# A change to a kernel

A Trainium2 kernel in Tile for eight cores. Each change is traced through the code before it is run; then its result is given, and at the end why.

## The inputs

From the reference program:

~~~python
D_MODEL = 1024
BATCH = 1
SEQ = 512
DEPTH = 1
D_A = 1024
CONV_A = 3
D_B = 1024
CONV_B = 31
D_C = 1024
N_HEADS_C = 8
HEAD_C = D_C // N_HEADS_C
CHUNK = 128
N_BRANCH = 3
SPLITS = (D_A, 2 * D_A, 3 * D_A, 3 * D_A + D_B, 3 * D_A + 2 * D_B, 3 * D_A + 2 * D_B + 2 * D_C)
D_IN = 3 * D_A + 2 * D_B + 2 * D_C + N_BRANCH * D_MODEL
N_GROUPS_MOE = 4
EXPERTS_PER_GROUP = 8
N_EXPERTS = N_GROUPS_MOE * EXPERTS_PER_GROUP
TOP_K = 2
D_FF_EXPERT = 512
MOE_BLOCK = 128
RMS_EPS = 1e-6
LN_EPS = 1e-5
kernel_name = "hybrid_conv_gmlp_hmoe_encoder"
_drawn_inputs = setup_float32
def setup_float32(seed: int = 0) -> dict:
    key = jax.random.key(0)
    ks = jax.random.split(key, 26)
    def nrm(k, shape, scale):
        return jax.random.normal(k, shape, jnp.float32) * scale
    def gain(k, shape):
        return 1.0 + 0.02 * jax.random.normal(k, shape, jnp.float32)
    L, D = DEPTH, D_MODEL
    return {
        "x": nrm(ks[0], (BATCH, SEQ, D), 1.0),
        "norm_mix": gain(ks[1], (L, D)),
        "w_in": nrm(ks[2], (L, D, D_IN), D ** -0.5),
        "conv_a": nrm(ks[3], (L, CONV_A, D_A), CONV_A ** -0.5),
        "w_a_out": nrm(ks[4], (L, D_A, D), D_A ** -0.5),
        "conv_b": nrm(ks[5], (L, CONV_B, D_B), CONV_B ** -0.5),
        "ln_b_g": gain(ks[6], (L, D_B)),
        "ln_b_b": nrm(ks[7], (L, D_B), 0.02),
        "w_b_out": nrm(ks[8], (L, D_B, D), D_B ** -0.5),
        "ln_c_g": gain(ks[9], (L, D_C)),
        "ln_c_b": nrm(ks[10], (L, D_C), 0.02),
        "w_s": nrm(ks[11], (L, N_HEADS_C, CHUNK, CHUNK), CHUNK ** -0.5),
        "b_s": gain(ks[12], (L, N_HEADS_C, CHUNK)),
        "w_c_out": nrm(ks[13], (L, D_C, D), D_C ** -0.5),
        "w_o": nrm(ks[14], (L, D, D), D ** -0.5),
        "norm_ffn": gain(ks[15], (L, D)),
        "w_group": nrm(ks[16], (L, D, N_GROUPS_MOE), D ** -0.5),
        "b_group": nrm(ks[17], (L, N_GROUPS_MOE), 0.01),
        "w_router": nrm(ks[18], (L, D, N_EXPERTS), D ** -0.5),
        "b_router": nrm(ks[19], (L, N_EXPERTS), 0.01),
        "w1": nrm(ks[20], (L, N_EXPERTS, D, D_FF_EXPERT), D ** -0.5),
        "w3": nrm(ks[21], (L, N_EXPERTS, D, D_FF_EXPERT), D ** -0.5),
        "w2": nrm(ks[22], (L, N_EXPERTS, D_FF_EXPERT, D), D_FF_EXPERT ** -0.5),
        "norm_final": gain(ks[23], (D,)),
    }
def setup_float32(seed=0):
    import zlib
    import numpy as np
    out = dict(_drawn_inputs(seed))
    spreads = {}
    factors = {'ln_b_g': 14.351,
     'ln_b_b': 16.005,
     'ln_c_g': 17.052,
     'ln_c_b': 17.515,
     'b_s': 16.673,
     'b_group': 23.65,
     'b_router': 19.996,
     'norm_final': 8.436,
     'norm_ffn': 4.401}
    for name, (base, spread) in spreads.items():
        noise = np.random.default_rng([zlib.crc32(name.encode()), seed]).standard_normal(out[name].shape)
        drawn = base * np.exp(spread * noise) if base else spread * noise
        out[name] = __import__('jax').numpy.asarray(drawn.astype(out[name].dtype))
    for name, factor in factors.items():
        out[name] = (out[name] * factor).astype(out[name].dtype)
    return out
def setup_inputs():
    return {k: jnp.asarray(v).astype(jnp.bfloat16) for k, v in setup_float32(0).items()}
~~~

## The kernel

This version passes the check below.

~~~python
import concourse.bass as bass
import concourse.tile as tile
from concourse import mybir
DT = mybir.dt
F32, F32R, BF16, F16, U32 = DT.float32, DT.float32r, DT.bfloat16, DT.float16, DT.uint32
AF = mybir.ActivationFunctionType
ALU = mybir.AluOpType
AX = mybir.AxisListType
PSUM = bass.MemoryType.PSUM
GROUPS = [list(range(8))]
D = 1024
T = 512
FF = 512
NCH = 4
CORES = ("core_a", "core_b", "hbm")
def input_shard_spec():
    return {
        "conv_a": (None, None, CORES),
        "conv_b": (None, None, CORES),
        "w_a_out": (None, None, CORES),
        "w_b_out": (None, None, CORES),
        "w_c_out": (None, None, CORES),
        "w_o": (None, None, CORES),
        "ln_b_g": (None, CORES),
        "ln_b_b": (None, CORES),
        "ln_c_g": (None, CORES),
        "ln_c_b": (None, CORES),
        "w_s": (None, CORES, None, None),
        "b_s": (None, CORES, None),
        "w_group": (None, CORES, None),
        "w_router": (None, CORES, None),
    }
def kernel(tc, ins, outs):
    nc = tc.nc
    out = outs[0]
    pools = []
    def pool(**kw):
        p = tc.tile_pool(**kw)
        pools.append(p)
        return p.__enter__()
    const = pool(name="const", bufs=1)
    scr = pool(name="scr", bufs=1)
    ps = pool(name="ps", bufs=8, space=PSUM)
    dram = pool(name="dram", bufs=1, space=bass.MemoryType.DRAM)
    KB = 1024
    OFS = dict(xt=0, hs=8, ZC=0, ZA=8, ZB=16, hT=24, diag=40, LG=0, Y=0, OF=8, X2s=16, MT=24, X2=32,
               xe0=88, xe1=90, ye0=92, ye1=94)
    for i, n in enumerate(("v", "u", "val", "gate", "xa", "ca", "ba", "ga", "gc", "gb")):
        OFS["w_" + n] = 56 + 4 * i
    for g in (2, 3):
        for i, n in enumerate(("w1", "w3", "w2")):
            OFS[f"{n}_{g}"] = 40 + 24 * (g - 2) + 8 * i
    WOF = dict(v=0, val=2, sg=4, u=6, zc=2, zt=8, vn=10, gt=0, xa=4, t0=10, zn=2, sh=4, th=0, t_ga=12, t_gc=14,
               t_gb=16, macc=6, tmp=8, x2T=10, S=12, zp=18, tp=20.25, yc_in=22.5, ya_in=23.5, yb_in=24.5, m16=25.5,
               x2b=26.5, of=27.5, sa0=0, sa1=2, ac0=4, ac1=5, iota=28.5)
    wk = pool(name="wk", bufs=1)
    def wt(shape, dtype, name):
        return wk.tile(shape, dtype, name=name, offset=int(WOF[name] * KB))
    ov = pool(name="ov", bufs=1)
    def big(shape, dtype, name):
        return ov.tile(shape, dtype, name=name, offset=OFS[name] * KB)
    def bank(shape, dtype=F32):
        return ps.tile(shape, dtype, tag="bank", name="bank")
    pid = nc.sync.partition_id()
    pid_v = nc.vector.partition_id()
    ctx = nc.allow_non_contiguous_dma(reason="small per-channel vectors")
    ctx.__enter__()
    xt = big([128, NCH, D], BF16, "xt")
    xin = ins["x"][0].rearrange("(c p) d -> p c d", p=128)
    for c in range(NCH):
        nc.sync.dma_start(out=xt[:, c, :], in_=xin[:, c, :])
    def colvec(name, src, n=1):
        t = const.tile([128, n], BF16, name=name + "_b")
        nc.sync.dma_start(out=t[:], in_=src)
        f = const.tile([128, n], F32, name=name)
        nc.vector.tensor_copy(out=f[:], in_=t[:])
        return f
    gmix = colvec("gmix", ins["norm_mix"][0].rearrange("(k p) -> p k", p=128), 8)
    BL = dict(xa=0, ba=1, ca=2, val=3, gate=4, u=5, v=6, ga=7, gb=8, gc=9)
    ORDER = ["v", "u", "val", "gate", "xa", "ca", "ba", "ga", "gc", "gb"]
    w_in = ins["w_in"][0].rearrange("(k p) n -> p k n", p=128)
    wraw = {}
    wst = pool(name="wst", bufs=2)
    wr = {}
    for nme in ORDER:
        w = wst.tile([128, 8, 128], BF16, name="wraw", tag="wraw")
        nc.sync.dma_start(out=w[:], in_=w_in[:, :, bass.ds(pid * 128 + BL[nme] * 1024, 128)])
        r = big([128, 8, 128], F32R, "w_" + nme)
        nc.gpsimd.tensor_copy(out=r[:], in_=w[:])
        wr[nme] = r
        if nme == "gate":
            cb = colvec("cb", ins["conv_b"][0].rearrange("k c -> c k"), 31)
            ca_w = colvec("ca_w", ins["conv_a"][0].rearrange("k c -> c k"), 3)
            wsb = const.tile([128, 128], BF16, name="wsb")
            nc.sync.dma_start(out=wsb[:], in_=ins["w_s"][0, 0])
            lcg = colvec("lcg", ins["ln_c_g"].rearrange("o c -> c o"))
            lcb_row = const.tile([1, 128], BF16, name="lcb_row")
            nc.sync.dma_start(out=lcb_row[:], in_=ins["ln_c_b"][:, :])
            bs_row = const.tile([1, 128], BF16, name="bs_row")
            nc.sync.dma_start(out=bs_row[:], in_=ins["b_s"][0])
            lbg = colvec("lbg", ins["ln_b_g"].rearrange("o c -> c o"))
            lbb = colvec("lbb", ins["ln_b_b"].rearrange("o c -> c o"))
    xs = const.tile([128, NCH, 128], BF16, name="xs")
    nc.sync.dma_start(out=xs[:], in_=xin[:, :, bass.ds(pid * 128, 128)])
    wo = {}
    for nme in ("w_a_out", "w_c_out", "w_b_out", "w_o"):
        t = const.tile([128, 8, 128], BF16, name=nme)
        nc.sync.dma_start(out=t[:], in_=ins[nme][0].rearrange("(k p) n -> p k n", p=128))
        wo[nme] = t
    gffn = colvec("gffn", ins["norm_ffn"][0].rearrange("(k p) -> p k", p=128), 8)
    gffn_s = colvec("gffn_s", ins["norm_ffn"][0, bass.ds(pid * 128, 128)].rearrange("(p o) -> p o", o=1))
    wgr_b = const.tile([128, 36], BF16, name="wgr_b")
    nc.sync.dma_start(out=wgr_b[:, 0:4], in_=ins["w_group"][0])
    nc.sync.dma_start(out=wgr_b[:, 4:36], in_=ins["w_router"][0])
    bias_b = const.tile([128, 36], BF16, name="bias_b")
    nc.sync.dma_start(out=bias_b[:, 0:4], in_=ins["b_group"].to_broadcast((128, 4)) if False else ins["b_group"][0].partition_broadcast(128))
    nc.sync.dma_start(out=bias_b[:, 4:36], in_=ins["b_router"][0].partition_broadcast(128))
    gfin_b = const.tile([128, 512], BF16, name="gfin_b")
    for h in range(2):
        nc.sync.dma_start(out=gfin_b[h * 64:(h + 1) * 64, :],
                          in_=ins["norm_final"][h * 512:(h + 1) * 512].partition_broadcast(64))
    w1 = ins["w1"][0].rearrange("e (k p) f -> e p k f", p=128)
    w3 = ins["w3"][0].rearrange("e (k p) f -> e p k f", p=128)
    w2 = ins["w2"][0].rearrange("e (k p) f -> e p k f", p=128)
    W1, W3, W2 = [], [], []
    ew = pool(name="ew", bufs=1)
    def load_expert(g, after=None):
        et = (lambda s, n: ew.tile(s, BF16, name=n)) if g < 2 else (lambda s, n: big(s, BF16, n))
        a = et([128, 8, FF], f"w1_{g}")
        b = et([128, 8, FF], f"w3_{g}")
        c = et([128, 4, D], f"w2_{g}")
        if after is not None:
            for t in (a, b, c):
                nc.vector.tensor_copy(out=t[:, 0, 0:1], in_=after)
        nc.sync.dma_start(out=a[:], in_=w1[bass.ds(pid + 8 * g, 1)].rearrange("o p k f -> (o p) k f"))
        nc.sync.dma_start(out=b[:], in_=w3[bass.ds(pid + 8 * g, 1)].rearrange("o p k f -> (o p) k f"))
        nc.sync.dma_start(out=c[:], in_=w2[bass.ds(pid + 8 * g, 1)].rearrange("o p k f -> (o p) k f"))
        W1.append(a)
        W3.append(b)
        W2.append(c)
    identf = const.tile([128, 128], F32, name="identf")
    nc.gpsimd.memset(identf[:], 1.0)
    nc.gpsimd.affine_select(out=identf[:], in_=identf[:], pattern=[[-1, 128]], compare_op=ALU.is_equal,
                            fill=0.0, base=0, channel_multiplier=1)
    ident2 = const.tile([128, 128], BF16, name="ident2")
    nc.vector.tensor_scalar_mul(out=ident2[:], in0=identf[:], scalar1=2.0)
    identb = const.tile([128, 128], BF16, name="identb")
    nc.vector.tensor_copy(out=identb[:], in_=identf[:])
    onesb = const.tile([128, 128], BF16, name="onesb")
    nc.gpsimd.memset(onesb[:], 1.0)
    upper = const.tile([128, 128], BF16, name="upper")
    nc.gpsimd.affine_select(out=upper[:], in_=onesb[:], pattern=[[1, 128]], compare_op=ALU.is_gt,
                            fill=0.0, base=0, channel_multiplier=-1)
    iota = wt([128, 512], F16, "iota")
    nc.gpsimd.iota(out=iota[:], pattern=[[1, 512]], base=0, channel_multiplier=0,
                   allow_small_or_imprecise_dtypes=True)
    meta = const.tile([128, NCH, 3], F16, name="meta")
    nc.gpsimd.iota(out=meta[:, :, 0], pattern=[[128, NCH]], base=0, channel_multiplier=1,
                   allow_small_or_imprecise_dtypes=True)
    nc.gpsimd.memset(meta[:, :, 2], 1.0)
    ybuf = dram.tile([T, D], BF16, name="ybuf")
    zero = scr.tile([128, D], BF16, name="zero")
    nc.gpsimd.memset(zero[:], 0.0)
    nhalf = const.tile([128, NCH], F32, name="nhalf")
    nc.gpsimd.memset(nhalf[:], -0.5)
    def inv_sqrt(dst, src):
        nc.gpsimd.tensor_tensor(out=dst, in0=src, in1=nhalf[:, 0:src.shape[1]], op=ALU.pow)
    ss = const.tile([128, NCH], F32, name="ss")
    rs = const.tile([128, NCH], F32, name="rs")
    hs = big([128, NCH, D], F32, "hs")
    for c in range(NCH):
        junk = scr.tile([128, D], BF16, name="junk", tag="junk")
        nc.scalar.activation(out=junk[:], in_=xt[:, c, :], func=AF.Square, accum_out=ss[:, c:c + 1])
        nc.vector.tensor_scalar(out=rs[:, c:c + 1], in0=ss[:, c:c + 1], scalar1=1.0 / D, scalar2=1e-6,
                                op0=ALU.mult, op1=ALU.add)
        inv_sqrt(rs[:, c:c + 1], rs[:, c:c + 1])
        nc.vector.tensor_scalar_mul(out=hs[:, c, :], in0=xt[:, c, :], scalar1=rs[:, c:c + 1])
    hT = big([128, 8, T], F32R, "hT")
    for k in range(8):
        p = bank([128, T])
        for c in range(NCH):
            nc.tensor.transpose(p[:, c * 128:(c + 1) * 128], hs[:, c, k * 128:(k + 1) * 128], identf[:])
        if k % 2 == 0:
            nc.vector.tensor_scalar_mul(out=hT[:, k, :], in0=p[:], scalar1=gmix[:, k:k + 1])
        else:
            nc.scalar.activation(out=hT[:, k, :], in_=p[:], func=AF.Copy, scale=gmix[:, k:k + 1])
    diag = big([128, 31, 128], F32R, "diag")
    for k in range(31):
        nc.vector.tensor_scalar(out=diag[:, k, :], in0=identf[:], scalar1=cb[:, k:k + 1], scalar2=0.5,
                                op0=ALU.mult, op1=ALU.mult)
    wsT = const.tile([128, 128], F32R, name="wsT")
    p = bank([128, 128], BF16)
    nc.tensor.transpose(p[:], wsb[:], identb[:])
    nc.vector.tensor_copy(out=wsT[:], in_=p[:])
    wsTb = const.tile([128, 128], BF16, name="wsTb")
    nc.vector.tensor_copy(out=wsTb[:], in_=p[:])
    lcb_all = const.tile([128, 128], BF16, name="lcb_all")
    p = bank([128, 128])
    nc.tensor.matmul(p[:], lhsT=onesb[0:1, :], rhs=lcb_row[:], start=True, stop=True)
    nc.vector.tensor_copy(out=lcb_all[:], in_=p[:])
    rct = const.tile([128, 128], F32, name="rct")
    p = bank([128, 128])
    nc.tensor.matmul(p[:], lhsT=lcb_all[:], rhs=wsTb[:], start=True, stop=False)
    nc.tensor.matmul(p[:], lhsT=onesb[0:1, :], rhs=bs_row[:], start=False, stop=True)
    nc.vector.tensor_copy(out=rct[:], in_=p[:])
    hbg = const.tile([128, 1], F32, name="hbg")
    nc.vector.tensor_scalar_mul(out=hbg[:], in0=lbg[:], scalar1=0.5)
    hbb = const.tile([128, 1], F32, name="hbb")
    nc.vector.tensor_scalar_mul(out=hbb[:], in0=lbb[:], scalar1=0.5)
    gw = const.tile([128, 36], F32, name="gw")
    nc.vector.tensor_scalar_mul(out=gw[:], in0=wgr_b[:], scalar1=gffn_s[:])
    biasf = const.tile([128, 36], F32, name="biasf")
    nc.vector.tensor_copy(out=biasf[:], in_=bias_b[:])
    for c in range(NCH):
        nc.sync.dma_start(out=ybuf[c * 128:(c + 1) * 128, :], in_=zero[:])
    def proj(nme):
        p = bank([128, T])
        for k in range(8):
            nc.tensor.matmul(p[:], lhsT=wr[nme][:, k, :], rhs=hT[:, k, :], start=k == 0, stop=k == 7)
        return p
    def allgather(dst, src, pat):
        with tc.collective(replica_groups=GROUPS, shared_outs=[dst], sems=1) as cc:
            (recv,) = cc.sems
            inc = cc.remote_dma_broadcast_einops(dst, src, remote_sem=recv, repeat=pat)
            cc.wait_inc(recv, inc, acquire=[dst])
    def ln_stats(src3, nme):
        st = const.tile([128, 2 * NCH], F32, name=nme + "_st")
        sq = scr.tile([128, NCH, 128], F32, name="sq", tag="sq")
        nc.vector.tensor_reduce(out=st[:, 0:NCH], in_=src3, axis=AX.X, op=ALU.add)
        nc.scalar.activation(out=sq[:], in_=src3, func=AF.Square)
        nc.vector.tensor_reduce(out=st[:, NCH:], in_=sq[:], axis=AX.X, op=ALU.add)
        sa = const.tile([128, 8, 2 * NCH], F32, name=nme + "_sa")
        allgather(sa[:], st[:], "R p f -> S p R f")
        sm = const.tile([128, 2 * NCH], F32, name=nme + "_sm")
        nc.vector.tensor_reduce(out=sm[:], in_=sa[:].rearrange("p r f -> p f r"), axis=AX.X, op=ALU.add)
        mv = const.tile([128, 2 * NCH], F32, name=nme + "_mv")
        nc.vector.tensor_scalar_mul(out=mv[:], in0=sm[:], scalar1=1.0 / D)
        m2 = const.tile([128, NCH], F32, name=nme + "_m2")
        nc.vector.tensor_mul(out=m2[:], in0=mv[:, 0:NCH], in1=mv[:, 0:NCH])
        rstd = const.tile([128, NCH], F32, name=nme + "_rstd")
        nc.vector.tensor_sub(out=rstd[:], in0=mv[:, NCH:], in1=m2[:])
        nc.vector.tensor_scalar(out=rstd[:], in0=rstd[:], scalar1=0.0, scalar2=1e-5, op0=ALU.max, op1=ALU.add)
        inv_sqrt(rstd[:], rstd[:])
        return mv, rstd
    pv = bank([128, NCH, 128])
    for c in range(NCH):
        for k in range(8):
            nc.tensor.matmul(pv[:, c, :], lhsT=hT[:, k, c * 128:(c + 1) * 128], rhs=wr["v"][:, k, :],
                             start=k == 0, stop=k == 7)
    v = wt([128, NCH, 128], F32, "v")
    nc.scalar.activation(out=v[:], in_=pv[:], func=AF.Gelu_apprx_tanh)
    vm, vr = ln_stats(v[:], "lc")
    p = proj("val")
    val = wt([128, T], F32, "val")
    nc.vector.tensor_copy(out=val[:], in_=p[:])
    p = proj("gate")
    sg = wt([128, T], F32, "sg")
    nc.scalar.activation(out=sg[:], in_=p[:], func=AF.Tanh, scale=0.5)
    zp = wt([128, T + 32], F32R, "zp")
    nc.gpsimd.memset(zp[:, 0:16].bitcast(F32), 0.0)
    nc.gpsimd.memset(zp[:, 16 + T:].bitcast(F32), 0.0)
    nc.vector.scalar_tensor_tensor(out=zp[:, 16:16 + T], in0=sg[:], scalar=1.0, in1=val[:], op0=ALU.add, op1=ALU.mult)
    p = proj("u")
    u = wt([128, T], F32, "u")
    nc.scalar.activation(out=u[:], in_=p[:], func=AF.Gelu_apprx_tanh)
    pz = bank([128, T])
    for k in range(31):
        nc.tensor.matmul(pz[:], lhsT=diag[:, k, :], rhs=zp[:, 1 + k:1 + k + T], start=k == 0, stop=k == 30)
    zc = wt([128, T], F32, "zc")
    nc.scalar.activation(out=zc[:], in_=pz[:], func=AF.Copy)
    pzt = bank([128, NCH, 128])
    for c in range(NCH):
        nc.tensor.transpose(pzt[:, c, :], zc[:, c * 128:(c + 1) * 128], identf[:])
    zt = wt([128, NCH, 128], F32, "zt")
    nc.vector.tensor_copy(out=zt[:], in_=pzt[:])
    zm, zr = ln_stats(zt[:], "lb")
    vn = wt([128, NCH, 128], F32R, "vn")
    for c in range(NCH):
        nc.vector.tensor_scalar(out=vn[:, c, :], in0=v[:, c, :], scalar1=vm[:, c:c + 1], scalar2=vr[:, c:c + 1],
                                op0=ALU.subtract, op1=ALU.mult)
    pc = bank([128, NCH, 128])
    for c in range(NCH):
        nc.tensor.matmul(pc[:, c, :], lhsT=vn[:, c, :], rhs=wsT[:], start=True, stop=True)
    gt = wt([128, NCH, 128], F32, "gt")
    nc.vector.scalar_tensor_tensor(out=gt[:], in0=pc[:], scalar=lcg[:], in1=rct[:].unsqueeze(1).to_broadcast((128, NCH, 128)),
                                   op0=ALU.mult, op1=ALU.add)
    yc_in = wt([128, T], F16, "yc_in")
    nc.vector.tensor_mul(out=yc_in[:], in0=gt[:].rearrange("p c f -> p (c f)"), in1=u[:])
    ZC = big([128, 8, T], F16, "ZC")
    allgather(ZC[:], yc_in[:], "R p f -> S p R f")
    load_expert(0, yc_in[:, 0:1])
    load_expert(1, yc_in[:, 0:1])
    p = proj("xa")
    xa = wt([128, T], F32, "xa")
    nc.scalar.activation(out=xa[:], in_=p[:], func=AF.Copy)
    p = proj("ca")
    tp = wt([128, T + 2], F32, "tp")
    nc.gpsimd.memset(tp[:, 0:1], 0.0)
    nc.gpsimd.memset(tp[:, T + 1:], 0.0)
    nc.vector.tensor_mul(out=tp[:, 1:1 + T], in0=p[:], in1=xa[:])
    t0 = wt([128, T], F32, "t0")
    nc.vector.tensor_scalar_mul(out=t0[:], in0=tp[:, 0:T], scalar1=ca_w[:, 0:1])
    for k in (1, 2):
        nc.vector.scalar_tensor_tensor(out=t0[:], in0=tp[:, k:k + T], scalar=ca_w[:, k:k + 1], in1=t0[:],
                                       op0=ALU.mult, op1=ALU.add)
    p = proj("ba")
    ya_in = wt([128, T], F16, "ya_in")
    nc.vector.tensor_mul(out=ya_in[:], in0=p[:], in1=t0[:])
    ZA = big([128, 8, T], F16, "ZA")
    allgather(ZA[:], ya_in[:], "R p f -> S p R f")
    zn = wt([128, NCH, 128], F32, "zn")
    for c in range(NCH):
        nc.vector.tensor_scalar(out=zn[:, c, :], in0=zt[:, c, :], scalar1=zm[:, c:c + 1], scalar2=zr[:, c:c + 1],
                                op0=ALU.subtract, op1=ALU.mult)
    pzn = bank([128, T])
    for c in range(NCH):
        nc.tensor.transpose(pzn[:, c * 128:(c + 1) * 128], zn[:, c, :], identf[:])
    sh = wt([128, T], F32, "sh")
    th = wt([128, T], F32, "th")
    nc.scalar.activation(out=sh[:], in_=pzn[:], func=AF.Identity, scale=hbg[:], bias=hbb[:])
    nc.scalar.activation(out=th[:], in_=pzn[:], func=AF.Tanh, scale=hbg[:], bias=hbb[:])
    yb_in = wt([128, T], F16, "yb_in")
    nc.vector.scalar_tensor_tensor(out=yb_in[:], in0=th[:], scalar=1.0, in1=sh[:], op0=ALU.add, op1=ALU.mult)
    ZB = big([128, 8, T], F16, "ZB")
    allgather(ZB[:], yb_in[:], "R p f -> S p R f")
    G = {}
    for nme in ("ga", "gc", "gb"):
        p = proj(nme)
        t = wt([128, T], F32, "t_" + nme)
        nc.scalar.activation(out=t[:], in_=p[:], func=AF.Tanh, scale=0.5)
        G[nme] = t
    macc = wt([128, T], F32, "macc")
    tmp = wt([128, T], F32, "tmp")
    m16 = wt([128, T], F16, "m16")
    for i, (Z, wn, gn) in enumerate(((ZC, "w_c_out", "gc"), (ZA, "w_a_out", "ga"), (ZB, "w_b_out", "gb"))):
        p = bank([128, T])
        for r in range(8):
            nc.tensor.matmul(p[:], lhsT=wo[wn][:, r, :], rhs=Z[:, r, :], start=r == 0, stop=r == 7)
        dst = macc if i == 0 else tmp
        nc.vector.scalar_tensor_tensor(out=dst[:], in0=G[gn][:], scalar=1.0, in1=p[:], op0=ALU.add, op1=ALU.mult)
        if i:
            nc.vector.tensor_add(out=(macc if i == 1 else m16)[:], in0=macc[:], in1=tmp[:])
    MT = big([128, 8, T], F16, "MT")
    allgather(MT[:], m16[:], "R p f -> S p R f")
    px = bank([128, T])
    for c in range(NCH):
        nc.tensor.matmul(px[:, c * 128:(c + 1) * 128], lhsT=xs[:, c, :], rhs=ident2[:], start=c == 0, stop=False,
                         skip_group_check=True)
    for r in range(8):
        nc.tensor.matmul(px[:], lhsT=wo["w_o"][:, r, :], rhs=MT[:, r, :], start=False, stop=r == 7,
                         skip_group_check=True)
    x2T = wt([128, T], F32, "x2T")
    nc.scalar.activation(out=x2T[:], in_=px[:], func=AF.Copy, scale=0.5)
    pl = bank([128, NCH, 36])
    for c in range(NCH):
        nc.tensor.matmul(pl[:, c, :], lhsT=x2T[:, c * 128:(c + 1) * 128], rhs=gw[:], start=True, stop=True)
    pt = bank([128, NCH, 128])
    for c in range(NCH):
        nc.tensor.transpose(pt[:, c, :], x2T[:, c * 128:(c + 1) * 128], identf[:])
    lg = const.tile([128, NCH, 37], F32, name="lg")
    nc.vector.tensor_copy(out=lg[:, :, 0:36], in_=pl[:])
    x2b = wt([128, NCH, 128], BF16, "x2b")
    nc.scalar.activation(out=x2b[:], in_=pt[:], func=AF.Copy)
    x2q = scr.tile([128, NCH, 128], F32, name="sq", tag="sq")
    nc.scalar.activation(out=x2q[:], in_=pt[:], func=AF.Square)
    nc.vector.tensor_reduce(out=lg[:, :, 36], in_=x2q[:], axis=AX.X, op=ALU.add)
    LG = big([128, 8, NCH, 37], F32, "LG")
    X2 = big([128, 8, NCH, 128], BF16, "X2")
    with tc.collective(replica_groups=GROUPS, shared_outs=[LG[:], X2[:]], sems=2) as cc:
        r0, r1 = cc.sems
        inc = cc.remote_dma_broadcast_einops(LG[:], lg[:], remote_sem=r0, repeat="R p c f -> S p R c f")
        inc1 = cc.remote_dma_broadcast_einops(X2[:], x2b[:], remote_sem=r1, repeat="R p c f -> S p R c f")
        cc.wait_inc(r0, inc, acquire=[LG[:]])
        cc.wait_inc(r1, inc1, acquire=[X2[:]])
    load_expert(2, X2[:, 7, 0, 0:1])
    load_expert(3, X2[:, 7, 0, 0:1])
    L = const.tile([128, NCH, 37], F32, name="L")
    nc.vector.tensor_reduce(out=L[:], in_=LG[:].rearrange("p r c f -> p c f r"), axis=AX.X, op=ALU.add)
    rt = const.tile([128, NCH], F32, name="rt")
    nc.vector.tensor_scalar(out=rt[:], in0=L[:, :, 36], scalar1=1.0 / D, scalar2=1e-6, op0=ALU.mult, op1=ALU.add)
    inv_sqrt(rt[:], rt[:])
    lo = const.tile([128, NCH, 36], F32, name="lo")
    nc.vector.tensor_mul(out=lo[:], in0=L[:, :, 0:36], in1=rt[:].unsqueeze(2).to_broadcast((128, NCH, 36)))
    nc.vector.tensor_add(out=lo[:], in0=lo[:], in1=biasf[:].unsqueeze(1).to_broadcast((128, NCH, 36)))
    gm = const.tile([128, NCH], F32, name="gm")
    nc.vector.reduce_max(out=gm[:], in_=lo[:, :, 0:4], axis=AX.X)
    gd = const.tile([128, NCH, 4], F32, name="gd")
    nc.vector.tensor_sub(out=gd[:], in0=lo[:, :, 0:4], in1=gm[:].unsqueeze(2).to_broadcast((128, NCH, 4)))
    oh = const.tile([128, NCH, 4], F32, name="oh")
    nc.vector.tensor_scalar(out=oh[:], in0=gd[:], scalar1=0.0, scalar2=None, op0=ALU.is_equal)
    ge = const.tile([128, NCH, 4], F32, name="ge")
    nc.scalar.activation(out=ge[:], in_=gd[:], func=AF.Exp)
    gsum = const.tile([128, NCH], F32, name="gsum")
    nc.vector.tensor_reduce(out=gsum[:], in_=ge[:], axis=AX.X, op=ALU.add)
    e4 = const.tile([128, NCH, 4, 8], F32, name="e4")
    nc.vector.tensor_mul(out=e4[:], in0=lo[:, :, 4:36].rearrange("p c (g e) -> p c g e", g=4),
                         in1=oh[:].unsqueeze(3).to_broadcast((128, NCH, 4, 8)))
    el = const.tile([128, NCH, 8], F32, name="el")
    nc.vector.tensor_reduce(out=el[:], in_=e4[:].rearrange("p c g e -> p c e g"), axis=AX.X, op=ALU.add)
    m1 = const.tile([128, NCH], F32, name="m1")
    nc.vector.reduce_max(out=m1[:], in_=el[:], axis=AX.X)
    is1 = const.tile([128, NCH, 8], F32, name="is1")
    nc.vector.tensor_tensor(out=is1[:], in0=el[:], in1=m1[:].unsqueeze(2).to_broadcast((128, NCH, 8)), op=ALU.is_equal)
    el2 = const.tile([128, NCH, 8], F32, name="el2")
    nc.vector.scalar_tensor_tensor(out=el2[:], in0=is1[:], scalar=-1e30, in1=el[:], op0=ALU.mult, op1=ALU.add)
    m2 = const.tile([128, NCH], F32, name="m2")
    nc.vector.reduce_max(out=m2[:], in_=el2[:], axis=AX.X)
    is2 = const.tile([128, NCH, 8], F32, name="is2")
    nc.vector.tensor_tensor(out=is2[:], in0=el2[:], in1=m2[:].unsqueeze(2).to_broadcast((128, NCH, 8)), op=ALU.is_equal)
    dd = const.tile([128, NCH], F32, name="dd")
    nc.vector.tensor_sub(out=dd[:], in0=m2[:], in1=m1[:])
    ed = const.tile([128, NCH], F32, name="ed")
    nc.scalar.activation(out=ed[:], in_=dd[:], func=AF.Exp)
    den = const.tile([128, NCH], F32, name="den")
    nc.vector.scalar_tensor_tensor(out=den[:], in0=ed[:], scalar=1.0, in1=gsum[:], op0=ALU.add, op1=ALU.mult)
    wt1 = const.tile([128, NCH], F32, name="wt1")
    nc.vector.reciprocal(out=wt1[:], in_=den[:])
    wt2 = const.tile([128, NCH], F32, name="wt2")
    nc.vector.tensor_mul(out=wt2[:], in0=wt1[:], in1=ed[:])
    me1 = is1[:, :, bass.ds(pid_v, 1)].rearrange("p c o -> p (c o)")
    me2 = is2[:, :, bass.ds(pid_v, 1)].rearrange("p c o -> p (c o)")
    sel = const.tile([128, NCH], F32, name="sel")
    nc.vector.tensor_add(out=sel[:], in0=me1, in1=me2)
    selg = const.tile([128, NCH, 4], BF16, name="selg")
    nc.vector.tensor_mul(out=selg[:], in0=oh[:], in1=sel[:].unsqueeze(2).to_broadcast((128, NCH, 4)))
    pp = bank([128, NCH, 4])
    for c in range(NCH):
        nc.tensor.matmul(pp[:, c, :], lhsT=upper[:], rhs=selg[:, c, :], start=True, stop=c == 0)
        for b in range(c):
            nc.tensor.matmul(pp[:, c, :], lhsT=onesb[:], rhs=selg[:, b, :], start=False, stop=b == c - 1)
    wa = const.tile([128, NCH], F32, name="wa")
    nc.vector.tensor_mul(out=wa[:], in0=me1, in1=wt1[:])
    wb = const.tile([128, NCH], F32, name="wb")
    nc.vector.tensor_mul(out=wb[:], in0=me2, in1=wt2[:])
    nc.vector.tensor_add(out=meta[:, :, 1], in0=wa[:], in1=wb[:])
    gofs = const.tile([128, 4], F32, name="gofs")
    nc.gpsimd.iota(out=gofs[:], pattern=[[128, 4]], base=1, channel_multiplier=0,
                   allow_small_or_imprecise_dtypes=True)
    sl4 = const.tile([128, NCH, 4], F32, name="sl4")
    nc.vector.tensor_add(out=sl4[:], in0=pp[:], in1=gofs[:].unsqueeze(1).to_broadcast((128, NCH, 4)))
    nc.vector.tensor_mul(out=sl4[:], in0=sl4[:], in1=selg[:])
    slot = const.tile([128, NCH], F32, name="slot")
    nc.vector.tensor_reduce(out=slot[:], in_=sl4[:], axis=AX.X, op=ALU.add)
    nc.vector.tensor_scalar_add(out=slot[:], in0=slot[:], scalar1=-1.0)
    X2s = big([128, 8, NCH, 128], BF16, "X2s")
    for c in range(NCH):
        nc.scalar.activation(out=X2s[:, :, c, :], in_=X2[:, :, c, :], func=AF.Copy, scale=rt[:, c:c + 1])
    S = wt([128, NCH, 512], BF16, "S")
    for c in range(NCH):
        nc.vector.tensor_scalar(out=S[:, c, :], in0=iota[:], scalar1=slot[:, c:c + 1], scalar2=None, op0=ALU.is_equal)
    pm = bank([128, 4, 4])
    for g in range(4):
        for c in range(NCH):
            nc.tensor.matmul(pm[:, g, 0:3], lhsT=S[:, c, g * 128:(g + 1) * 128], rhs=meta[:, c, :],
                             start=c == 0, stop=c == NCH - 1)
    ms = const.tile([128, 4, 3], F32, name="ms")
    nc.vector.tensor_copy(out=ms[:], in_=pm[:, :, 0:3])
    ixf = const.tile([128, 4], F32, name="ixf")
    nc.vector.tensor_scalar(out=ixf[:], in0=ms[:, :, 2], scalar1=-4096.0, scalar2=4096.0, op0=ALU.mult, op1=ALU.add)
    nc.vector.tensor_add(out=ixf[:], in0=ixf[:], in1=ms[:, :, 0])
    idx = const.tile([128, 4], U32, name="idx")
    nc.vector.tensor_copy(out=idx[:], in_=ixf[:])
    gB = gffn[:].unsqueeze(2)
    for g in range(4):
        xe = big([128, 8, 128], BF16, f"xe{g % 2}")
        for h in range(2):
            p = bank([128, 4, 128])
            for i in range(4):
                k = h * 4 + i
                for c in range(NCH):
                    nc.tensor.matmul(p[:, i, :], lhsT=X2s[:, k, c, :], rhs=S[:, c, g * 128:(g + 1) * 128],
                                     start=c == 0, stop=c == NCH - 1)
            nc.vector.tensor_mul(out=xe[:, h * 4:(h + 1) * 4, :], in0=p[:],
                                 in1=gB[:, h * 4:(h + 1) * 4, :].to_broadcast((128, 4, 128)))
        pa = bank([128, 4, 128])
        pb = bank([128, 4, 128])
        for W, pq in ((W1[g], pa), (W3[g], pb)):
            for f in range(4):
                for k in range(8):
                    nc.tensor.matmul(pq[:, f, :], lhsT=W[:, k, f * 128:(f + 1) * 128], rhs=xe[:, k, :],
                                     start=k == 0, stop=k == 7)
        sa = wt([128, 4, 128], F32, f"sa{g % 2}")
        nc.scalar.activation(out=sa[:], in_=pa[:], func=AF.Silu)
        ac = wt([128, 4, 128], BF16, f"ac{g % 2}")
        nc.vector.tensor_mul(out=ac[:], in0=sa[:], in1=pb[:])
        ye = big([128, D], BF16, f"ye{g % 2}")
        for h in range(2):
            p = bank([128, 512])
            for f in range(4):
                nc.tensor.matmul(p[:], lhsT=ac[:, f, :], rhs=W2[g][:, f, h * 512:(h + 1) * 512],
                                 start=f == 0, stop=f == 3)
            if h == 0:
                nc.vector.tensor_scalar_mul(out=ye[:, 0:512], in0=p[:], scalar1=ms[:, g, 1:2])
            else:
                nc.scalar.activation(out=ye[:, 512:], in_=p[:], func=AF.Copy, scale=ms[:, g, 1:2])
        nc.gpsimd.indirect_dma_start(out=ybuf[:, :], out_offset=bass.IndirectOffsetOnAxis(ap=idx[:, g:g + 1], axis=0),
                                     in_=ye[:], in_offset=None, bounds_check=T - 1, oob_is_err=False)
    tokf = const.tile([128, NCH], F32, name="tokf")
    nc.gpsimd.iota(out=tokf[:], pattern=[[128, NCH]], base=0, channel_multiplier=1,
                   allow_small_or_imprecise_dtypes=True)
    own = const.tile([128, NCH, 64], BF16, name="own")
    for c in range(NCH):
        nc.vector.tensor_scalar(out=own[:, c, :], in0=iota[:, bass.ds(pid_v * 64, 64)], scalar1=tokf[:, c:c + 1],
                                scalar2=None, op0=ALU.is_equal)
    Y = big([128, 8, 512], BF16, "Y")
    with tc.collective(replica_groups=GROUPS, shared_outs=[Y[:]], sems=1) as cc:
        (recv,) = cc.sems
        inc = cc.remote_dma_broadcast_einops(Y[:], ybuf[:, :], remote_sem=recv,
                                             rearrange="R (S t) (h d) -> S (h t) R d", sizes={"h": 2})
        cc.wait_inc(recv, inc, acquire=[Y[:]])
    po = bank([128, 512])
    for h in range(2):
        for c in range(NCH):
            nc.tensor.matmul(po[h * 64:(h + 1) * 64, :], lhsT=own[:, c, :], rhs=X2[:, h * 4:(h + 1) * 4, c, :],
                             start=c == 0, stop=False, skip_group_check=True)
    for r in range(8):
        nc.tensor.matmul(po[:], lhsT=identb[:], rhs=Y[:, r, :], start=False, stop=r == 7, skip_group_check=True)
    fsq = scr.tile([128, 512], BF16, name="fsq", tag="junk")
    fss = const.tile([128, 1], F32, name="fss")
    nc.scalar.activation(out=fsq[:], in_=po[:], func=AF.Square, accum_out=fss[:])
    pair = const.tile([128, 128], F32, name="pair")
    nc.vector.tensor_copy(out=pair[:], in_=identf[:])
    nc.vector.tensor_add(out=pair[:, 0:64], in0=pair[:, 0:64], in1=identf[:, 64:128])
    nc.vector.tensor_add(out=pair[:, 64:128], in0=pair[:, 64:128], in1=identf[:, 0:64])
    pf = bank([128, 2])
    nc.tensor.matmul(pf[:, 0:1], lhsT=pair[:], rhs=fss[:], start=True, stop=True)
    fr = const.tile([128, 1], F32, name="fr")
    nc.vector.tensor_scalar(out=fr[:], in0=pf[:, 0:1], scalar1=1.0 / D, scalar2=1e-6, op0=ALU.mult, op1=ALU.add)
    inv_sqrt(fr[:], fr[:])
    of = wt([128, 512], BF16, "of")
    nc.vector.scalar_tensor_tensor(out=of[:], in0=po[:], scalar=fr[:], in1=gfin_b[:], op0=ALU.mult, op1=ALU.mult)
    OF = big([128, 8, 512], BF16, "OF")
    allgather(OF[:], of[:], "R p f -> S p R f")
    oap = out[0].rearrange("(r t) d -> t r d", r=8)
    for h in range(2):
        nc.sync.dma_start(out=oap[:, :, h * 512:(h + 1) * 512], in_=OF[h * 64:(h + 1) * 64, :, :])
    ctx.__exit__(None, None, None)
    for p in reversed(pools):
        p.__exit__(None, None, None)
~~~

## The check

Each version is built for the chip and then run in the instruction-level simulator with its race detector on. The run must end, and the outputs must be finite and agree with the reference within bounds. A version can fail by a data race, a semaphore race, a deadlock, NaN or inf, wrong values, a read of memory that it has not written, or a refusal by the build. The simulator fills memory that was never written with NaN and refuses most reads of bytes that still belong to an earlier tile. Tile gives a tile its slot at its first write; tiles of one tag take their slots in the order in which the code first writes them, while other ready work may be reordered; a deadlock over slots is found when the kernel is built.

## Change 1, to the kernel above

~~~diff
--- before.py
+++ after.py
@@ -2,7 +2,7 @@
 import concourse.tile as tile
 from concourse import mybir
 DT = mybir.dt
-F32, F32R, BF16, F16, U32 = DT.float32, DT.float32r, DT.bfloat16, DT.float16, DT.uint32
+F32, F32R, BF16, F16, U32, I32 = DT.float32, DT.float32r, DT.bfloat16, DT.float16, DT.uint32, DT.int32
 AF = mybir.ActivationFunctionType
 ALU = mybir.AluOpType
 AX = mybir.AxisListType
@@ -424,77 +424,132 @@
     selg = const.tile([128, NCH, 4], BF16, name="selg")
     nc.vector.tensor_mul(out=selg[:], in0=oh[:], in1=sel[:].unsqueeze(2).to_broadcast((128, NCH, 4)))
     pp = bank([128, NCH, 4])
+    pc = bank([128, 4])
+    for c in range(NCH):
+        nc.tensor.matmul(pc[:], lhsT=onesb[:], rhs=selg[:, c, :], start=c == 0, stop=c == NCH - 1)
     for c in range(NCH):
         nc.tensor.matmul(pp[:, c, :], lhsT=upper[:], rhs=selg[:, c, :], start=True, stop=c == 0)
         for b in range(c):
             nc.tensor.matmul(pp[:, c, :], lhsT=onesb[:], rhs=selg[:, b, :], start=False, stop=b == c - 1)
+    cnt = const.tile([128, 5], I32, name="cnt")
+    nc.vector.tensor_scalar(out=cnt[:, 0:4], in0=pc[:], scalar1=1.0, scalar2=128.0, op0=ALU.max, op1=ALU.min)
     wa = const.tile([128, NCH], F32, name="wa")
     nc.vector.tensor_mul(out=wa[:], in0=me1, in1=wt1[:])
     wb = const.tile([128, NCH], F32, name="wb")
     nc.vector.tensor_mul(out=wb[:], in0=me2, in1=wt2[:])
     nc.vector.tensor_add(out=meta[:, :, 1], in0=wa[:], in1=wb[:])
+    X2s = big([128, 8, NCH, 128], BF16, "X2s")
+    for c in range(NCH):
+        nc.scalar.activation(out=X2s[:, :, c, :], in_=X2[:, :, c, :], func=AF.Copy, scale=rt[:, c:c + 1])
+    pos = const.tile([128, NCH, 4], F32, name="pos")
+    nc.vector.tensor_copy(out=pos[:], in_=pp[:])
     gofs = const.tile([128, 4], F32, name="gofs")
     nc.gpsimd.iota(out=gofs[:], pattern=[[128, 4]], base=1, channel_multiplier=0,
                    allow_small_or_imprecise_dtypes=True)
-    sl4 = const.tile([128, NCH, 4], F32, name="sl4")
-    nc.vector.tensor_add(out=sl4[:], in0=pp[:], in1=gofs[:].unsqueeze(1).to_broadcast((128, NCH, 4)))
-    nc.vector.tensor_mul(out=sl4[:], in0=sl4[:], in1=selg[:])
-    slot = const.tile([128, NCH], F32, name="slot")
-    nc.vector.tensor_reduce(out=slot[:], in_=sl4[:], axis=AX.X, op=ALU.add)
-    nc.vector.tensor_scalar_add(out=slot[:], in0=slot[:], scalar1=-1.0)
-    X2s = big([128, 8, NCH, 128], BF16, "X2s")
-    for c in range(NCH):
-        nc.scalar.activation(out=X2s[:, :, c, :], in_=X2[:, :, c, :], func=AF.Copy, scale=rt[:, c:c + 1])
-    S = wt([128, NCH, 512], BF16, "S")
-    for c in range(NCH):
-        nc.vector.tensor_scalar(out=S[:, c, :], in0=iota[:], scalar1=slot[:, c:c + 1], scalar2=None, op0=ALU.is_equal)
-    pm = bank([128, 4, 4])
-    for g in range(4):
+    nc.vector.tensor_reduce(out=cnt[:, 4:5], in_=pc[:], axis=AX.X, op=ALU.max)
+    counts = const.tile([128, 4], F32, name="counts")
+    nc.vector.tensor_copy(out=counts[:], in_=pc[:])
+    gB = gffn[:].unsqueeze(2)
+    def moe_round(rnd):
+        sl4 = const.tile([128, NCH, 4], F32, name="sl4")
+        selm = const.tile([128, NCH, 4], F32, name="selm")
+        nc.vector.scalar_tensor_tensor(out=selm[:], in0=pos[:], scalar=128.0 * (rnd + 1), in1=selg[:],
+                                       op0=ALU.is_lt, op1=ALU.mult)
+        nc.vector.tensor_add(out=sl4[:], in0=pos[:], in1=gofs[:].unsqueeze(1).to_broadcast((128, NCH, 4)))
+        if rnd:
+            nc.vector.scalar_tensor_tensor(out=selm[:], in0=pos[:], scalar=128.0 * rnd, in1=selm[:],
+                                           op0=ALU.is_ge, op1=ALU.mult)
+            nc.vector.tensor_scalar_add(out=sl4[:], in0=sl4[:], scalar1=-128.0 * rnd)
+            c2 = const.tile([128, 4], F32, name="c2")
+            nc.vector.tensor_scalar(out=c2[:], in0=counts[:], scalar1=-128.0 * rnd, scalar2=1.0, op0=ALU.add,
+                                    op1=ALU.max)
+            nc.vector.tensor_scalar_min(out=cnt[:, 0:4], in0=c2[:], scalar1=128.0)
+        nc.vector.tensor_mul(out=sl4[:], in0=sl4[:], in1=selm[:])
+        slot = const.tile([128, NCH], F32, name="slot")
+        nc.vector.tensor_reduce(out=slot[:], in_=sl4[:], axis=AX.X, op=ALU.add)
+        nc.vector.tensor_scalar_add(out=slot[:], in0=slot[:], scalar1=-1.0)
+        _, ns = nc.values_load_multi_w_load_instructions(
+            cnt[0:1, 0:4], engines=[mybir.EngineType.PE], min_val=1, max_val=128,
+            skip_runtime_bounds_check_because="clamped to 1..128")
+        shp = [nc.tensor.shape_register(g) for g in range(4)]
+        for g in range(4):
+            nc.tensor.move_shape([shp[g]], [[(1, ns[g])]])
+        S = wt([128, NCH, 512], BF16, "S")
         for c in range(NCH):
-            nc.tensor.matmul(pm[:, g, 0:3], lhsT=S[:, c, g * 128:(g + 1) * 128], rhs=meta[:, c, :],
-                             start=c == 0, stop=c == NCH - 1)
-    ms = const.tile([128, 4, 3], F32, name="ms")
-    nc.vector.tensor_copy(out=ms[:], in_=pm[:, :, 0:3])
-    ixf = const.tile([128, 4], F32, name="ixf")
-    nc.vector.tensor_scalar(out=ixf[:], in0=ms[:, :, 2], scalar1=-4096.0, scalar2=4096.0, op0=ALU.mult, op1=ALU.add)
-    nc.vector.tensor_add(out=ixf[:], in0=ixf[:], in1=ms[:, :, 0])
-    idx = const.tile([128, 4], U32, name="idx")
-    nc.vector.tensor_copy(out=idx[:], in_=ixf[:])
-    gB = gffn[:].unsqueeze(2)
-    for g in range(4):
-        xe = big([128, 8, 128], BF16, f"xe{g % 2}")
-        for h in range(2):
-            p = bank([128, 4, 128])
-            for i in range(4):
-                k = h * 4 + i
-                for c in range(NCH):
-                    nc.tensor.matmul(p[:, i, :], lhsT=X2s[:, k, c, :], rhs=S[:, c, g * 128:(g + 1) * 128],
-                                     start=c == 0, stop=c == NCH - 1)
-            nc.vector.tensor_mul(out=xe[:, h * 4:(h + 1) * 4, :], in0=p[:],
-                                 in1=gB[:, h * 4:(h + 1) * 4, :].to_broadcast((128, 4, 128)))
-        pa = bank([128, 4, 128])
-        pb = bank([128, 4, 128])
-        for W, pq in ((W1[g], pa), (W3[g], pb)):
-            for f in range(4):
-                for k in range(8):
-                    nc.tensor.matmul(pq[:, f, :], lhsT=W[:, k, f * 128:(f + 1) * 128], rhs=xe[:, k, :],
-                                     start=k == 0, stop=k == 7)
-        sa = wt([128, 4, 128], F32, f"sa{g % 2}")
-        nc.scalar.activation(out=sa[:], in_=pa[:], func=AF.Silu)
-        ac = wt([128, 4, 128], BF16, f"ac{g % 2}")
-        nc.vector.tensor_mul(out=ac[:], in0=sa[:], in1=pb[:])
-        ye = big([128, D], BF16, f"ye{g % 2}")
-        for h in range(2):
-            p = bank([128, 512])
-            for f in range(4):
-                nc.tensor.matmul(p[:], lhsT=ac[:, f, :], rhs=W2[g][:, f, h * 512:(h + 1) * 512],
-                                 start=f == 0, stop=f == 3)
-            if h == 0:
-                nc.vector.tensor_scalar_mul(out=ye[:, 0:512], in0=p[:], scalar1=ms[:, g, 1:2])
-            else:
-                nc.scalar.activation(out=ye[:, 512:], in_=p[:], func=AF.Copy, scale=ms[:, g, 1:2])
-        nc.gpsimd.indirect_dma_start(out=ybuf[:, :], out_offset=bass.IndirectOffsetOnAxis(ap=idx[:, g:g + 1], axis=0),
-                                     in_=ye[:], in_offset=None, bounds_check=T - 1, oob_is_err=False)
+            nc.vector.tensor_scalar(out=S[:, c, :], in0=iota[:], scalar1=slot[:, c:c + 1], scalar2=None,
+                                    op0=ALU.is_equal)
+        ms = const.tile([128, 4, 3], F32, name="ms")
+        idx = const.tile([128, 4], U32, name="idx")
+        xes, acs = {}, {}
+        def gather(g):
+            xe = big([128, 8, 128], BF16, f"xe{g % 2}")
+            for h in range(2):
+                p = bank([128, 4, 128])
+                for i in range(4):
+                    k = h * 4 + i
+                    for c in range(NCH):
+                        nc.tensor.matmul(p[:, i, :].shape_from_register(shp[g]), lhsT=X2s[:, k, c, :],
+                                         rhs=S[:, c, g * 128:(g + 1) * 128].shape_from_register(shp[g]),
+                                         start=c == 0, stop=c == NCH - 1)
+                nc.vector.tensor_mul(out=xe[:, h * 4:(h + 1) * 4, :], in0=p[:],
+                                     in1=gB[:, h * 4:(h + 1) * 4, :].to_broadcast((128, 4, 128)))
+            xes[g] = xe
+        def up(g):
+            pa = bank([128, 4, 128])
+            pb = bank([128, 4, 128])
+            for W, pq in ((W1[g], pa), (W3[g], pb)):
+                for f in range(4):
+                    for k in range(8):
+                        nc.tensor.matmul(pq[:, f, :].shape_from_register(shp[g]),
+                                         lhsT=W[:, k, f * 128:(f + 1) * 128],
+                                         rhs=xes[g][:, k, :].shape_from_register(shp[g]),
+                                         start=k == 0, stop=k == 7)
+            sa = wt([128, 4, 128], F32, f"sa{g % 2}")
+            nc.scalar.activation(out=sa[:], in_=pa[:], func=AF.Silu)
+            ac = wt([128, 4, 128], BF16, f"ac{g % 2}")
+            nc.vector.tensor_mul(out=ac[:], in0=sa[:], in1=pb[:])
+            acs[g] = ac
+        def down(g):
+            ye = big([128, D], BF16, f"ye{g % 2}")
+            for h in range(2):
+                p = bank([128, 512])
+                for f in range(4):
+                    nc.tensor.matmul(p[:], lhsT=acs[g][:, f, :], rhs=W2[g][:, f, h * 512:(h + 1) * 512],
+                                     start=f == 0, stop=f == 3)
+                if h == 0:
+                    nc.vector.tensor_scalar_mul(out=ye[:, 0:512], in0=p[:], scalar1=ms[:, g, 1:2])
+                else:
+                    nc.scalar.activation(out=ye[:, 512:], in_=p[:], func=AF.Copy, scale=ms[:, g, 1:2])
+            nc.gpsimd.indirect_dma_start(out=ybuf[:, :],
+                                         out_offset=bass.IndirectOffsetOnAxis(ap=idx[:, g:g + 1], axis=0),
+                                         in_=ye[:], in_offset=None, bounds_check=T - 1, oob_is_err=False)
+        gather(0)
+        pm = bank([128, 4, 4])
+        for g in range(4):
+            for c in range(NCH):
+                nc.tensor.matmul(pm[:, g, 0:3], lhsT=S[:, c, g * 128:(g + 1) * 128], rhs=meta[:, c, :],
+                                 start=c == 0, stop=c == NCH - 1)
+        nc.vector.tensor_copy(out=ms[:], in_=pm[:, :, 0:3])
+        ixf = const.tile([128, 4], F32, name="ixf")
+        nc.vector.tensor_scalar(out=ixf[:], in0=ms[:, :, 2], scalar1=-4096.0, scalar2=4096.0, op0=ALU.mult,
+                                op1=ALU.add)
+        nc.vector.tensor_add(out=ixf[:], in0=ixf[:], in1=ms[:, :, 0])
+        nc.vector.tensor_copy(out=idx[:], in_=ixf[:])
+        gather(1)
+        up(0)
+        for g in range(1, 4):
+            if g < 3:
+                gather(g + 1)
+            up(g)
+            down(g - 1)
+        down(3)
+    moe_round(0)
+    top = nc.values_load(cnt[0:1, 4:5], min_val=0, max_val=T, skip_runtime_bounds_check_because="a count of tokens")
+    with tc.If(top > 128):
+        moe_round(1)
+        with tc.If(top > 256):
+            moe_round(2)
+            moe_round(3)
     tokf = const.tile([128, NCH], F32, name="tokf")
     nc.gpsimd.iota(out=tokf[:], pattern=[[128, NCH]], base=0, channel_multiplier=1,
                    allow_small_or_imprecise_dtypes=True)
~~~

### Trace

1. The diff in order.
   - `I32` is added to the dtypes.
   - A new bank tile `pc` [128, 4] takes four matmuls with `onesb` and `selg`.
   - `cnt` [128, 5] I32 is made from `pc`: columns 0:4 are clamped to 1..128, and column 4 is a maximum.
   - `X2s` moves ahead of the slot computation. `pos` and `counts` are copies of `pp` and `pc`.
   - The expert stage becomes `moe_round(rnd)`. It has a slot mask, PE registers loaded from `cnt`, four shape registers, and `gather`, `up`, `down` in a skewed order.
   - In `gather` and `up`, the matmul output and moving operand carry `.shape_from_register(shp[g])`.
   - Rounds 1 to 3 sit under `tc.If(top > 128)` and `tc.If(top > 256)`.

2. `pc`. The group is `start=c == 0` to `stop=c == NCH - 1` over one [128, 4] region, and its matmuls are issued before the `pp` groups. Both are bank tiles of tag "bank" in distinct slots, so no `start` clears the other's bits. With all-ones weights, every partition gets the total number of this core's selected tokens per group. The old Python name `pc` (branch C) was consumed by `gt` long before, so rebinding it is harmless.

3. `cnt`. `nc.vector.tensor_scalar(out=cnt[:, 0:4], in0=pc[:], ...)` has one PSUM input and an SBUF output, which is legal. Column 4 comes from a `tensor_reduce` with `ALU.max` into I32. Is that low-precision accumulation? A maximum of integers up to 512 is exact in fp32, and no sum is formed. Partition 0 of all five columns is written before `cnt[0:1, 0:4]` and `cnt[0:1, 4:5]` are loaded. This closes.

4. Slot numbers in round 0. `pos` is the exclusive rank of a token within its expert's list. `selm = (pos < 128) * selg`, and `sl4 = (pos + gofs) * selm` with `gofs = 1, 129, 257, 385`. For group 2, rank 0 gives 257 and then slot 256; rank 31 gives slot 287. Unselected tokens give -1, which matches no entry of `iota`. Ranks from 128 on are masked away instead of spilling into the next group. The one-hot `S` therefore fills columns g*128 to g*128 + n_g - 1, the same range that n_g covers. In round 1, `selm` adds `pos >= 128`, and `sl4` drops by 128, so rank 128 in group 0 gives slot 0. The arithmetic is sound.

5. `X2s` moved earlier. Its inputs `X2` and `rt` are written well before. Its bytes at 16 to 24 KB are those of `ZB`, whose last reader is the third branch matmul, before the MT exchange. Nothing between the new and old places claims that region.

6. Tile reuse in the skewed order. `xe0` is written by gather(0), read by up(0), then rewritten by gather(2), which the code places after up(0). `xe1`: gather(1), up(1), gather(3). `ac0`: up(0), down(0), up(2), since at g = 1 the order is gather(2), up(1), down(0). `ac1`: up(1), down(1), up(3). `ye0`: down(0), down(2). Each rewrite comes after the last read in program order. Can the eight banks deadlock? gather(0) takes two in turn, `pm` one, up two, down two; each is freed by a Vector or Scalar read that needs no later bank. No cycle is seen.

7. Weight columns. `pm` uses full 128-column weights `S` with no shape register, so `ms` is written on all 128 partitions. For an empty slot, `ms[:, :, 2]` is 0 and `ixf` is 4096, above `bounds_check=T - 1`, so its row is dropped from the scatter. Rubbish in rows of `ye` from n_g on would never reach `ybuf`.

8. Is every byte that is read also written? The matmul in `gather` is `nc.tensor.matmul(p[:, i, :].shape_from_register(shp[g]), lhsT=X2s[:, k, c, :], rhs=S[:, c, g * 128:(g + 1) * 128].shape_from_register(shp[g]), ...)`, and the register holds `[(1, ns[g])]`, a step of 1 and a count of n_g. There are 512 tokens with two experts each over 32 experts, about 32 per expert on average. Taking n_0 = 32 for the sake of numbers: for i = 0 columns 0 to 31 of `p` are written; for i = 1 columns 128 to 159; for i = 3 columns 384 to 415. Columns 32 to 127, 160 to 255, 288 to 383 and 416 to 511 get no write under this tile.

9. The reader is static: `nc.vector.tensor_mul(out=xe[:, h * 4:(h + 1) * 4, :], in0=p[:], ...)`. It takes all 512 columns, 2048 bytes per partition. Does anything fill the rest beforehand? No memset of `p` is in `gather`. The `start=True` of each i = 0..3 clears bits only: the Trainium skill's PSUM page states that `first_mm` clears the bits over the bank and leaves unwritten bytes with their old data. What old data is it? The pool has eight banks of one tag, and dozens of bank tiles, from the `hT` transposes to `pl`, `pt`, `pp` and `pc`, have gone through them. The unwritten columns still belong to an earlier tile of that bank, or were never written at all. The check refuses either kind of read.

10. Could n_g be 128 for every expert, so that nothing is left over? That needs each of the 32 experts to have at least 128 tokens, 4096 selections against the 1024 that exist. At most eight experts over all cores can reach 128, so most groups leave a remainder on every core's run as a whole. The lower clamp of 1 makes a count of zero write one column only.

11. The same pattern returns in `up`: `pq[:, f, :].shape_from_register(shp[g])` writes n_g of 128 columns, while `in_=pa[:]` for Silu and `in1=pb[:]` read all of them. Dropping the rows at the scatter, as in step 7, protects the final values, but not the reads that occur before it.

12. Conditional rounds. `top` is at most 512, so rounds 0 to 3 cover 4 * 128 ranks. With counts near 32, or several times that under skewed routing, the blocks may or may not run. Round 0 comes first in either case, so their content does not change the first failure.

13. Weighing. Slot numbers, tile reuse order and moved writes hold. The fault of step 9 is certain on every schedule: the first `tensor_mul` after a dynamic-width gather reads PSUM columns that its tile never wrote. The stale-tile refusal should come first, in round 0's gather. The forecast is a refused read of unwritten or stale memory.

Verdict before the run: it reads memory that it has not written, or goes out of bounds (chance of passing: 14 in 100).

### Result

The version read memory that it had not written, or went out of bounds.

~~~text
concourse.bass_interp.WorkerFailure: Worker process crashed during simulation: 1 (exit code 1), 2 (exit code 1), 3 (exit code 1), 4 (exit code 1), 5 (exit code 1), 6 (exit code 1), 7 (exit code 1), 8 (exit code 1)
Worker 1 raised RuntimeError: Attempt to read data for psum tensor bank_880 (id: 34) accessed memory that's potentially conflicting with
- bank_667 (line 63, id: 26)
(The other workers' errors are in this exception's `raised`, and on stderr.)
~~~

## Trying a fix

Step 9 found this: `bank_880` (id 34) is the `p` of `gather`, and its static read meets columns still belonging to `bank_667` (id 26), eight ids earlier. Step 11's `pa` and `pb` share the slip. Each tile needs a full write before its narrowed matmuls.

~~~diff
--- before.py
+++ after.py
@@ -486,4 +486,5 @@
             for h in range(2):
                 p = bank([128, 4, 128])
+                nc.vector.memset(p[:], 0.0)
                 for i in range(4):
                     k = h * 4 + i
@@ -498,4 +499,6 @@
             pa = bank([128, 4, 128])
             pb = bank([128, 4, 128])
+            nc.vector.memset(pa[:], 0.0)
+            nc.vector.memset(pb[:], 0.0)
             for W, pq in ((W1[g], pa), (W3[g], pb)):
                 for f in range(4):
~~~

Each `memset` claims all 512 columns, and the `start=True` matmuls then overwrite the first n_g of each block. The remainder stays 0 through `xe`, Silu, `ac` and `ye`, and the scatter drops those rows. No tile is added; the banks are now claimed by Vector, whose earlier reads free them, so no slot cycle is seen. What remains is a hidden fault in the registers or the conditional rounds, which weighs less than the evidence for a pass. Chance of passing: 78 in 100.

The patched version passed the check.

The pass shows that with the three `memset` calls no stale read is left in `gather` or `up`; it was not run on a chip. The patch cures the fault and keeps the narrowed matmuls. It gives up tiles whose first write is a matmul: TensorE now waits for a full-width Vector write. "Each tile needs a full write before its narrowed matmuls" is too strict: a full-width first matmul of each slice would cover the columns too. "Vector, whose earlier reads free them" is too narrow: Scalar's Silu and Copy reads free banks too. The pass does not show whether rounds 1 to 3 ran.

## Why change 1 failed

The deciding rule comes from the section on the check: the simulator refuses most reads of bytes that still belong to an earlier tile, whatever later becomes of the value. Before the change, the matmuls that now stand in `gather` and `up` wrote all 128 columns of each slice, so the four slices covered what the static readers take.

A chip would not be harmed, by the code. The PSUM page says unwritten bytes keep old data, but each stale column stays in its own slot. Those of `p` end in `xe`, where the narrowed matmuls of `up` do not read them; `down` turns those of `pa` and `pb` into rows of `ye` whose index is 4096, which `bounds_check=T - 1` drops.

The trace in hindsight. Step 9 decided it, with step 8's widths, and both hold. Step 10's "on every core's run" does not follow from its count: the eight experts that could reach 128 would be enough to fill all four groups on two cores, although in this run all eight workers crashed. Step 4's statement that `S` fills the range that n_g covers fails for a count of zero, where the clamp makes n_g 1 and `S` fills no column of the group. Recounted: 512 tokens times 2 is 1024 selections, 32 per expert on average; 32 times 128 is 4096; 1024 / 128 is 8; group 2's rank 31 gives slot 287.

Step 8's 32 is an assumed count, not one printed. The result settles step 9's either-or for the reported read: the bytes belonged to an earlier tile. It does not show step 11's reads in `up`, which come later; no run reached them without a cure. The patched version clears `pa` and `pb` as well, so its pass does not test them separately. Step 7's dropping of unused rows holds.

To carry over. When matmul outputs are narrowed by a run-time count, check that the group's first matmul, or some other write, covers every column that a static reader of the same PSUM tile takes.
